# A change to a kernel

A Trainium2 kernel in raw Bass. Each change is traced through the code before it is run; then its result is given, and at the end why.

## The inputs

From the reference program:

~~~python
D_MODEL = 1024
BATCH = 1
SEQ = 1024
DEPTH = 2
DEC_BATCH = 8
DEC_SEQ = 1
PAST_LEN = 256
PAGE_SIZE = 128
N_A_LAYERS = DEPTH // 2
N_B_LAYERS = DEPTH - N_A_LAYERS
HG_HEADS = 8
HG_DK = D_MODEL // HG_HEADS
HG_DV = D_MODEL // HG_HEADS
CHUNK = 64
DA_HEADS = 4
DA_HEAD_DIM = D_MODEL // (2 * DA_HEADS)
Q_BLOCK = 128
N_BUCKETS = 32
MAX_DISTANCE = 128
D_FF = ((-(-8 * D_MODEL // 3)) + 255) // 256 * 256
EPS = 1e-6
kernel_name = 'yoco_hgrn2_diffattn_decode_step'
_drawn_inputs = setup_inputs
def setup_inputs(seed: int = 0) -> dict:
    key = jax.random.key(seed)
    ks = jax.random.split(key, 26)
    n_pages = PAST_LEN // PAGE_SIZE
    n_used = DEC_BATCH * n_pages
    n_pool = n_used + max(1, n_used // 4)
    f32 = jnp.float32
    def nrm(k, shape, scale):
        return jax.random.normal(k, shape, f32) * scale
    def gain(k, shape):
        return 1.0 + 0.02 * jax.random.normal(k, shape, f32)
    kv_shape = (n_pool, PAGE_SIZE, DA_HEADS, 2 * DA_HEAD_DIM)
    page_table = jax.random.permutation(ks[5], n_pool)[:n_used].reshape(DEC_BATCH, n_pages).astype(jnp.int32)
    return {
        'x_prompt': nrm(ks[0], (BATCH, SEQ, D_MODEL), 1.0),
        'x_sample': nrm(ks[1], (DEC_BATCH, DEC_SEQ, D_MODEL), 1.0),
        'cache_k': nrm(ks[2], kv_shape, 1.0),
        'cache_v': nrm(ks[3], kv_shape, 1.0),
        'state_hgrn': nrm(ks[4], (N_A_LAYERS, DEC_BATCH, HG_HEADS, HG_DK, HG_DV), 0.3),
        'page_table': page_table,
        'w_in_a': nrm(ks[6], (N_A_LAYERS, D_MODEL, 4 * D_MODEL), D_MODEL ** -0.5),
        'lower_bound': nrm(ks[7], (N_A_LAYERS + 1, D_MODEL), 0.1),
        'gnorm_a': gain(ks[8], (N_A_LAYERS, D_MODEL)),
        'w_out_a': nrm(ks[9], (N_A_LAYERS, D_MODEL, D_MODEL), D_MODEL ** -0.5),
        'w_q_b': nrm(ks[10], (N_B_LAYERS, D_MODEL, D_MODEL), D_MODEL ** -0.5),
        'lambda_q1': nrm(ks[11], (N_B_LAYERS, DA_HEAD_DIM), 0.1),
        'lambda_k1': nrm(ks[12], (N_B_LAYERS, DA_HEAD_DIM), 0.1),
        'lambda_q2': nrm(ks[13], (N_B_LAYERS, DA_HEAD_DIM), 0.1),
        'lambda_k2': nrm(ks[14], (N_B_LAYERS, DA_HEAD_DIM), 0.1),
        'subln_b': gain(ks[15], (N_B_LAYERS, 2 * DA_HEAD_DIM)),
        'w_out_b': nrm(ks[16], (N_B_LAYERS, D_MODEL, D_MODEL), D_MODEL ** -0.5),
        'kv_norm': gain(ks[17], (D_MODEL,)),
        'w_kv': nrm(ks[18], (D_MODEL, 2 * D_MODEL), D_MODEL ** -0.5),
        'rel_bias': nrm(ks[19], (N_BUCKETS, DA_HEADS), 0.5),
        'norm_mix': gain(ks[20], (DEPTH, D_MODEL)),
        'norm_ffn': gain(ks[21], (DEPTH, D_MODEL)),
        'w_gate_up': nrm(ks[22], (DEPTH, D_MODEL, 2 * D_FF), D_MODEL ** -0.5),
        'w_down': nrm(ks[23], (DEPTH, D_FF, D_MODEL), D_FF ** -0.5),
        'norm_final': gain(ks[24], (D_MODEL,)),
    }
def setup_inputs(seed=0):
    import zlib
    import numpy as np
    out = dict(_drawn_inputs(seed))
    spreads = {}
    factors = {'gnorm_a': 4.17,
     'lambda_q2': 64.0,
     'lambda_k2': 29.721,
     'subln_b': 28.805,
     'kv_norm': 2.875,
     'norm_ffn': 2.76,
     'norm_final': 7.886,
     'lambda_q1': 2.81}
    for name, (base, spread) in spreads.items():
        noise = np.random.default_rng([zlib.crc32(name.encode()), seed]).standard_normal(out[name].shape)
        drawn = base * np.exp(spread * noise) if base else spread * noise
        out[name] = __import__('jax').numpy.asarray(drawn.astype(out[name].dtype))
    for name, factor in factors.items():
        out[name] = (out[name] * factor).astype(out[name].dtype)
    return out
~~~

## The kernel

This version passes the check below. Parts that the changes do not touch are left out, as marked.

~~~python
import math
from contextlib import ExitStack
import numpy as np
import concourse.bass as bass
from concourse import mybir
F32 = mybir.dt.float32
F32R = mybir.dt.float32r
BF16 = mybir.dt.bfloat16
I32 = mybir.dt.int32
U16 = mybir.dt.uint16
ALU = mybir.AluOpType
ACT = mybir.ActivationFunctionType
AX = mybir.AxisListType.X
P = 128
D = 1024
C = D // P
SEQ = 1024
NB = SEQ // P
DEC = 8
T = SEQ + DEC
# ... lines 21 to 51 left out
def build(nc, i, o):
    ctx = ExitStack()
    with ctx:
# ... lines 55 to 65 left out
        xh_at = cursor[0]
        XH = place("act_hi", [P, C, T], F32R)
        xl_at = cursor[0]
        XL = place("act_lo", [P, C, T], F32R)
        XH32 = at("act_hi_scratch", [P, C, T], F32, xh_at)
        XL32 = at("act_whole", [P, C, T], F32, xl_at)
        WST = place("w_stage", [P, SLAB])
        w_slots_at = cursor[0]
        WH = [place(f"w_hi{s}", [P, SLAB], F32R) for s in range(2)]
        WL = [place(f"w_lo{s}", [P, SLAB], F32R) for s in range(2)]
        rs_at = cursor[0]
        RS = place("rstd", [P, T])
        ident = place("ident", [P, P])
        ones = place("ones", [P, P])
        pick = place("pick", [P, 16])
        CT = place("vectors", [P, 80])
        lbv = place("lower_bound_cols", [P, C])
        oml = place("one_minus_lb", [P, C])
        tmp8 = place("tmp8", [P, 3 * C])
        lam = place("lam", [P, 8])
        epst = place("eps_col", [P, 1])
        lnt = place("ln_table", [P, 1])
        c31 = place("far_bias", [P, AH])
        stat = place("stats", [P, 2, 8])
        s0e = place("eps_s0_squared", [P, AH, NB])
        ms = place("mean_square", [P, NB])
        rfac = place("row_factor", [P, NB])
        frs = place("final_rstd", [P, NB + 1])
        KS = place("k_sample", [P, C, DEC])
        VSF = place("v_sample", [P, C, DEC])
        QS = place("q_sample", [P, C, DEC])
        PT = place("page_ids", [1, DEC * NPG], I32)
        arena = (cursor[0] + 63) // 64 * 64
        assert arena + 65536 <= nc.sbuf_usable_end, (arena, nc.sbuf_usable_end)
        PS = ctx.enter_context(nc.psum_tensor("ps", [P, 8, 512], F32))
        x_spill = nc.dram_tensor("x_spill", (P, C * T), F32, kind="Internal").ap()
        o_spill = nc.dram_tensor("o_spill", (P, C * T), F32, kind="Internal").ap()
        q_rows = nc.dram_tensor("q_sample_rows", (DEC, D), F32, kind="Internal").ap()
        dist_rows = nc.dram_tensor("dist_rows", (AH, 384), F32, kind="Internal").ap()
        IO_BEFORE = (NB + 1, 0)
        def sem(name):
            return ctx.enter_context(nc.semaphore(name))
        w_hi = sem("w_hi")
        w_scaled = sem("w_scaled")
        w_split = sem("w_split")
# ... lines 111 to 117 stand in the diff
        whole_ready = sem("whole_ready")
        norm_sq = sem("norm_sq")
        hi_ready = sem("hi_ready")
        x_spilled = sem("x_spilled")
        norm_acc = sem("norm_acc")
        proj_full = sem("proj_full")
        proj_free = sem("proj_free")
        ffn_down_full = sem("ffn_down_full")
        ffn_silu = sem("ffn_silu")
        ffn_prod = sem("ffn_prod")
        ffn_gu_full = sem("ffn_gu_full")
        ffn_h_ready = sem("ffn_h_ready")
        ffn_down_free = sem("ffn_down_free")
        ffn_hh = sem("ffn_hh")
        hg_free = sem("hg_free")
        hg_full = sem("hg_full")
        hg_f_ready = sem("hg_f_ready")
        hg_k_ready = sem("hg_k_ready")
        hg_diag_full = sem("hg_diag_full")
        hg_qp_ready = sem("hg_qp_ready")
        hg_tot = sem("hg_tot")
        hg_p_full = sem("hg_p_full")
        hg_spread_done = sem("hg_spread_done")
        hg_s_ready = sem("hg_s_ready")
        hg_vt_full = sem("hg_vt_full")
        hg_vt_ready = sem("hg_vt_ready")
        hg_kst_full = sem("hg_kst_full")
        hg_kst_ready = sem("hg_kst_ready")
        hg_kv_full = sem("hg_kv_full")
        hg_state_ready = sem("hg_state_ready")
        hg_state_out = sem("hg_state_out")
        hg_o_full = sem("hg_o_full")
        hg_o_copied = sem("hg_o_copied")
        hg_vb_full = sem("hg_vb_full")
        s0_in = sem("s0_in")
        hg_s0f = sem("hg_s0f")
        hg_s1_ready = sem("hg_s1_ready")
        s1_out = sem("s1_out")
        hg_os_full = sem("hg_os_full")
        hg_os_copied = sem("hg_os_copied")
        hg_osq = sem("hg_osq")
        hg_on_full = sem("hg_on_full")
        hg_oln = sem("hg_oln")
        hg_ors = sem("hg_ors")
        hg_on = sem("hg_on")
# ... lines 163 to 234 left out
        xs_in = sem("xs_in")
# ... lines 236 to 238 left out
        vec_full = sem("vec_full")
        lam_full = sem("lam_full")
        ys_full = sem("ys_full")
        vec_ready = sem("vec_ready")
        vec_exp = sem("vec_exp")
        vec_step = sem("vec_step")
        chunk_in = [sem(f"chunk_in{c}") for c in range(C)]
        io_full = [sem(f"io_full{s}") for s in range(2)]
        io_copied = [sem(f"io_copied{s}") for s in range(2)]
# ... lines 248 to 269 left out
        xs = part("x_stage", [P, NB, D])
        xss = part("x_stage_sample", [DEC, D])
# ... lines 272 to 365 left out
        LAST_ROWS_A = [(), (), (0,), (2,), (4,), (6,), (), ()]
        LAST_ROWS_B = [(), (), (1,), (3,), (5,), (7,), (), ()]
        SCORES_MID = {1: 0, 3: 3, 5: 6}
        SCORES_END = {1: 1, 2: 2, 3: 4, 4: 5, 5: 7}
        LAST = (AH - 1) * NB
        EARLY_ROWS = 6
        FILL_A = [(4,), (6,), (8,), (10,), (11,), (12,), (13,), (15,)]
        FILL_B = [(5,), (7,), (9,), (), (), (), (14,), ()]
        WOB_TILES = ([(s, 2 * s + m, t) for s in range(4) for m in range(2) for t in range(2)]
                     + [(s, (2 * s + m) % C, 2) for s in range(2, 6) for m in range(2)])
        def rows_a(h, n):
            return () if h == 0 else (LAST_ROWS_A if h == AH - 1 else ROWS_A)[n]
        def rows_b(h, n):
            return () if h == 0 else (LAST_ROWS_B if h == AH - 1 else ROWS_B)[n]
        def fills(table, h, n):
            return [12 * h + r for r in table[n] if 12 * h + r < 12 * AH]
        def block_span(b):
            return slice(b * P, T if b == NB - 1 else (b + 1) * P)
        @block.sync
        def _(sp):
            def slab(n, parts):
                sp.wait_ge(w_split, n + OPENED)
                for dst, src in parts:
                    sp.dma_start(dst, src).then_inc(w_staged, 16)
            st8 = WST[:].rearrange("p (k m n) -> p k m n", k=C, m=2)
            w_in = i["w_in_a"][0].rearrange("(k p) n -> p k n", p=P)
            wd_st = WST[:].rearrange("p (k n) -> p k n", k=2)
            def square(n0, count, wmat, start=0):
                src = wmat.rearrange("(k p) n -> p k n", p=P)
                st = WST[:].rearrange("p (k n) -> p k n", k=C)
                with sp.Fori(start, count) as j:
                    slab(j + n0, [(st[:, 4 * u:4 * u + 4, :], src[:, 4 * u:4 * u + 4, bass.ds(j * 256, 256)])
                                  for u in range(2)])
            def ffn(n0, l):
                gu = i["w_gate_up"][l].rearrange("(k p) n -> p k n", p=P)
                dn = i["w_down"][l].rearrange("(j k p) n -> j p k n", k=2, p=P)
                def gate_up(n, c):
                    slab(n, [(st8[:, :, u, :], gu[:, :, bass.ds(c * P + u * DFF, P)]) for u in range(2)])
                def down(n, j):
                    slab(n, [(wd_st[:, u:u + 1, :], dn[bass.ds(j, 1), :, u:u + 1, :].squeeze(0))
                             for u in range(2)])
                gate_up(n0, 0)
                gate_up(n0 + 1, 1)
                with sp.Fori(0, NPAIR - 1) as j:
                    gate_up(j * 3 + n0 + 2, j * 2 + 2)
                    gate_up(j * 3 + n0 + 3, j * 2 + 3)
# ... lines 412 to 420 stand in the diff
                                     for u in range(2)])
            def out_early(n0, wmat, start, count):
                src = wmat.rearrange("(k p) n -> p k n", p=P)
                st = WST[:].rearrange("p (k n) -> p k n", k=C)
                with sp.Fori(start, count) as j:
                    slab(j + n0, [(st[:, 3 * u:3 * u + 3, :], src[:, 3 * u:3 * u + 3, bass.ds(j * 256, 256)])
                                  for u in range(2)])
            def out_late(n, wmat):
                src = wmat.rearrange("(k p) n -> p k n", p=P)
                slab(n, [(wd_st[:, u:u + 1, :], src[:, EARLY + u:EARLY + u + 1, :]) for u in range(2)])
            out_early(S_WOA, i["w_out_a"][0], 0, 4)
            out_late(S_WOA + 4, i["w_out_a"][0])
            ffn(S_F0, 0)
            square(S_Q, 4, i["w_q_b"][0])
            w_kv = i["w_kv"].rearrange("(k p) n -> p k n", p=P)
            w_out_b = i["w_out_b"][0].rearrange("(k p) n -> p k n", p=P)
            st = WST[:].rearrange("p (k n) -> p k n", k=C)
            def columns(n, src, c0):
                slab(n, [(st[:, 4 * u:4 * u + 4, :], src[:, 4 * u:4 * u + 4, c0:c0 + 256]) for u in range(2)])
            for h in range(AH):
                columns(S_KV + 2 * h, w_kv, 256 * h)
                columns(S_KV + 2 * h + 1, w_kv, D + 256 * h)
            columns(S_WOB, w_out_b, 0)
            kc = i["cache_k"].rearrange("n t h d -> n t (h d)")
            vc = i["cache_v"].rearrange("n t h d -> n t (h d)")
            def page(cache, dst, signal, b, g):
                pid = sp.value_load(PT[0:1, 2 * b + g:2 * b + g + 1], min_val=0, max_val=i["cache_k"].shape[0] - 1)
                sp.dma_start(dst[:], cache[bass.ds(pid, 1)].squeeze(0)).then_inc(signal, 16)
            def query(b):
                sp.dma_start(QBC[b % 2][:], bass.AP(q_rows.tensor, b * D, [[0, P], [1, D]])).then_inc(dq_in[b % 2], 16)
            def v_pages(b):
                for g in range(NPG):
                    page(vc, VPG[b % 4][g], v_page_in[b % 4], b, g)
            sp.wait_ge(pt_in, 16)
            sp.wait_ge(dq_stored, 16)
            sp.wait_ge(at_av_full, 3 * NB + OPENED)
            sp.wait_ge(v_out[0], 16 * 12)
            sp.wait_ge(kv_turned, 36)
            query(0)
            for b in range(DEC):
                if b:
                    sp.wait_ge(pg_scored, b + OPENED)
                page(kc, KPG[0], k_page_in, b, 0)
                if b:
                    sp.wait_ge(d_halves, b)
# ... lines 466 to 471 left out
            sp.wait_ge(at_av_full, AH * NB + OPENED)
            sp.wait_ge(v_out[1], 16 * 12)
            v_pages(0)
            v_pages(1)
            sp.wait_ge(pg_scored, DEC + OPENED)
            sp.wait_ge(d_halves, DEC)
# ... lines 478 to 480 left out
            for b in range(4, DEC):
                sp.wait_ge(pv_full, b - 3)
# ... lines 483 to 487 left out
            for b in range(NB):
                sp.wait_ge(io_copied[0], IO_BEFORE[0] + b + 1)
                sp.wait_ge(io_copied[1], IO_BEFORE[1] + b + 1)
                sp.dma_start(y_rows[b], YT[b][:]).then_inc(y_out[b % 2], 16)
            sp.wait_ge(io_copied[0], IO_BEFORE[0] + NB + 1)
            sp.dma_start(o["y_sample"].rearrange("b a d -> (b a) d"), YS[:]).then_inc(y_out[0], 16)
            sp.wait_ge(y_out[0], 16 * (NB // 2 + 1))
            sp.wait_ge(y_out[1], 16 * NB // 2)
        @block.gpsimd
        def _(pool):
# ... lines 498 to 504 left out
            step(g.memset(ident[:], 0.0))
            step(g.affine_select(out=ident[:], in_=ident[:], compare_op=ALU.not_equal, fill=1.0, base=0,
                                 pattern=[[-1, P]], channel_multiplier=1))
            step(g.memset(ones[:], 1.0))
# ... lines 509 to 524 left out
            def split(n, cols=SLAB, gain=None):
# ... lines 526 to 544 left out
                for part in parts:
                    last = g.tensor_tensor(hi[:, part], WST[:, part], ones[:, 0:1].to_broadcast([P, quarter]), ALU.mult)
# ... lines 547 to 573 left out
        def _(pe):
# ... lines 575 to 587 left out
            def norm_sum(ph):
                pe.wait_ge(norm_acc, (nth(ph) + 1) * (C - 1))
                pe.matmul(PS[:, 6, :], ones[:], RS[:, 0:512], start=True, stop=True)
                pe.matmul(PS[:, 7, :], ones[:], RS[:, 512:SEQ], start=True, stop=True).then_inc(late_ss_full, 1)
            def norm_sum_sample(ph):
                pe.wait_ge(late_ln, 2 * LATE.index(ph) + 1)
                pe.matmul(PS[:, 6, 0:DEC], ones[:], RS[:, SEQ:T], start=True, stop=True).then_inc(late_ss_full, 1)
# ... lines 595 to 633 left out
                            if m == 0 and t == 0:
                                pe.wait_ge(ffn_down_full, downs * 24 + F * 12 + OPENED)
                                retire(ffn_gu_full, c * 6 + F * 6)
                def down(p, par, slot, n, before):
                    pe.wait_ge(w_split, n + 1 + OPENED)
                    pe.wait_ge(ffn_h_ready, p * 6 + (F * 3 + 6))
                    wh = WH[slot][:].rearrange("p (k n) -> p k n", k=2)
                    wl = WL[slot][:].rearrange("p (k n) -> p k n", k=2)
                    for m in range(C):
                        for t in range(NT):
                            q = 3 * m + t
                            pe.wait_ge(ffn_down_free, p * 24 + (F * 12 + q + 1))
                            for k in range(2):
                                last = split_product(PS[:, 6 + q % 2, 0:TS], wh[:, k, m * P:(m + 1) * P],
                                                     wl[:, k, m * P:(m + 1) * P], HH[par][:, k, tile(t)],
                                                     HL[par][:, k, tile(t)], k == 0, k == 1)
                            last.then_inc(ffn_down_full, 1)
                            if q == 0:
                                retire(*before)
                gate_up(0, n0 % 2, n0, 0, first=True)
                gate_up(1, (n0 + 1) % 2, n0 + 1, 0)
                for j in range((NPAIR - 1) // 2):
                    for u in range(2):
                        n = n0 + 2 + 3 * u
                        gate_up(j * 4 + 2 * u + 2, n % 2, j * 6 + n, j * 2 + u)
                        gate_up(j * 4 + 2 * u + 3, (n + 1) % 2, j * 6 + n + 1, j * 2 + u)
                        down(j * 2 + u, u, (n + 2) % 2, j * 6 + n + 2,
                             (ffn_gu_full, j * 24 + (F * 6 + 12 * u + 24)))
                down(NPAIR - 1, (NPAIR - 1) % 2, (n0 + 3 * NPAIR - 1) % 2, n0 + 3 * NPAIR - 1,
                     (ffn_down_full, F * 12 + 24 * (NPAIR - 1) + OPENED))
            pe.sem_inc(ffn_down_free, 2)
            pe.sem_inc(proj_free, 6)
            pe.sem_inc(w_used, 1)
            pe.wait_ge(consts, 1)
            for b in range(NB):
                pe.wait_ge(chunk_in[b], 16)
                if b > 2:
                    pe.wait_ge(io_copied[0], b - 2)
                for c in range(C):
                    last = pe.transpose(PS[:, 2 * (b % 3) + c // 4, c % 4 * P:(c % 4 + 1) * P], xs[:, b, c * P:(c + 1) * P], ident[:])
                last.then_inc(io_full[0], 1)
            pe.wait_ge(vec_in, 16 * 11)
            pe.transpose(PS[:, 7, 0:78], RS[0:78, 0:P], ident[0:78, 0:78]).then_inc(vec_full, 1)
            pe.wait_ge(xs_in, 16)
            pe.wait_ge(io_copied[0], 6)
            for c in range(C):
# ... lines 680 to 692 stand in the diff
                pe.wait_ge(hg_free, idx + 1)
                group(s, m, t, t).then_inc(hg_full, 1)
                if m == 0 and t == 0:
                    retire(hg_full, idx)
            def hg_part(h, q):
                s, m, t = q // 6, q // 3 % 2, q % 3
                hg_group(h * 2 + s, s, m, t, h * 12 + q)
            def hg_norm(h):
                pe.wait_ge(hg_osq, h + 1)
                pe.wait_ge(hg_state_ready, (h + 1) * NB)
                for t in range(NT):
                    last = pe.matmul(PS[:, 5 + t, 0:TS], ones[:], RS[:, tile(t)], start=True, stop=True)
                last.then_inc(hg_on_full, 1)
            def hg_turn_v(h):
                pe.wait_ge(hg_free, h * 12 + 15)
                pe.wait_ge(hg_state_ready, h * NB)
                pe.wait_ge(hg_oln, h)
                for b in range(NB):
                    last = pe.transpose(PS[:, 5 + b // 4, (b % 4) * P:(b % 4 + 1) * P], V[:, b * P:(b + 1) * P], ident[:])
                    if b % 4 == 3:
                        last.then_inc(hg_vt_full, 1)
            def hg_diagonal(h):
                pe.wait_ge(hg_free, h * 12 + 6)
                pe.wait_ge(hg_k_ready, h + 1)
                pe.wait_ge(hg_o_copied, h * 2)
                for c in range(NB):
                    cs = slice(c * P, (c + 1) * P)
                    last = pe.matmul(PS[:, 3 + c // 4, (c % 4) * P:(c % 4 + 1) * P], K[h % 2][:, cs], Q[h % 2][:, cs],
                                     start=True, stop=True)
                last.then_inc(hg_diag_full, 1)
            def hg_level(h, l):
                half = LEVELS[l] // 2
                if l:
                    pe.wait_ge(hg_spread_done, h * NL + l)
                else:
                    pe.wait_ge(hg_qp_ready, h + 1)
                pe.wait_ge(hg_s_ready, h * (NL + 1) + max(l, 1))
                q = Q[h % 2][:, 0:SEQ].rearrange("p (c n u m) -> p c n u m", c=NB, u=2, m=half)
                for c in range(NB):
                    last = pe.matmul(PS[:, 3 + l % 2, c * 64:(c + 1) * 64], K[h % 2][:, c * P:(c + 1) * P], q[:, c, :, 1, :],
                                     start=True, stop=True)
                last.then_inc(hg_p_full, 1)
            def hg_spread_v(h):
                pe.wait_ge(hg_vt_ready, h * 2 + 2)
                for b in range(DEC):
                    last = pe.matmul(PS[:, 5 + b // 4, (b % 4) * P:(b % 4 + 1) * P],
                                     V[:, SEQ + b:SEQ + b + 1].to_broadcast([P, P]), ident[:], start=True, stop=True)
                last.then_inc(hg_vb_full, 1)
            def hg_turn_k(h):
                pe.wait_ge(hg_spread_done, (h + 1) * NL)
                pe.wait_ge(hg_s1_ready, (h + 1) * DEC)
                for c in range(NB):
                    last = pe.transpose(PS[:, 5 + c // 4, (c % 4) * P:(c % 4 + 1) * P], K[h % 2][:, c * P:(c + 1) * P], ident[:])
# ... lines 746 to 894 left out
            def kv_turn(g):
# ... lines 896 to 903 left out
                for b in range(3 if t < 2 else 2):
                    src = KTB[h % 2][:, u, (3 * t + b) * P:(3 * t + b + 1) * P] if u < 2 else VF[u - 2][:, b * P:(b + 1) * P]
                    last = pe.transpose(PS[:, 2, b * P:(b + 1) * P], src, ident[:])
# ... lines 907 to 926 left out
            def at_turn_weights(i):
# ... lines 928 to 930 left out
                for j in range(n + 1):
                    last = pe.transpose(PS[:, 3 + j // 4, (j % 4) * P:(j % 4 + 1) * P], PB[:, 2 * (i % 2), j * P:(j + 1) * P], ident[:])
# ... lines 933 to 941 left out
            def at_turn_rows(i, bank=2, before=0, at=0):
# ... lines 943 to 946 left out
                for c in range(2):
                    last = pe.transpose(PS[:, bank, at + c * P:at + (c + 1) * P], QA[:, 2 * h + c, n * P:(n + 1) * P], ident[:])
# ... lines 949 to 954 left out
            for m in range(C):
                last = pe.transpose(PS[0:DEC, 5 + m // 4, (m % 4) * P:(m % 4 + 1) * P], QS[:, m, :], ident[:])
# ... lines 957 to 988 left out
            def d_logits():
                pe.wait_ge(pg_scored, DEC + OPENED)
                pe.wait_ge(d_halves, DEC)
                for g in range(NPG):
                    pe.transpose(PS[0:64, 3, g * P:(g + 1) * P], STS[:, g, :], ident[:])
                pe.wait_ge(d_dve, D_DVE["prod"])
                pe.matmul(PS[0:64, 3, PAST:PAST + 1], DPR[:], ones[:, 0:1], start=True, stop=True).then_inc(d_pe, 1)
# ... lines 996 to 998 left out
            def d_turn_weights():
                pe.wait_ge(d_dve, D_DVE["weights"])
                for g in range(NPG):
                    pe.transpose(PS[:, 5, g * 64:(g + 1) * 64], DLG[:, g * P:(g + 1) * P], ident[0:64, 0:64])
                pe.wait_ge(d_dve, D_DVE["diag"])
                pe.matmul(PS[:, 6, 0:64], ones[0:64, :], DDG[:], start=True, stop=True).then_inc(d_pe, 1)
            def d_new_rows(s):
# ... lines 1006 to 1008 left out
                for m in range(C):
                    last = pe.transpose(PS[0:DEC, 5 + m // 4, (m % 4) * P:(m % 4 + 1) * P], (KS, VSF)[s][:, m, :], ident[:])
# ... lines 1011 to 1017 left out
            def d_turn_values():
                pe.wait_ge(d_act, D_ACT["rows"])
                for m in range(C):
                    last = pe.transpose(PS[:, 7, m * DEC:(m + 1) * DEC], OR[:, m * P:(m + 1) * P], ident[0:DEC, 0:DEC])
                last.then_inc(d_pe, 1)
            def d_sums():
                pe.wait_ge(d_act, D_ACT["sq"])
                pe.matmul(PS[:, 3, 0:64], ones[:], DSQ[:].rearrange("p c b -> p (c b)"), start=True,
# ... lines 1026 to 1057 left out
                elif w == 5:
                    d_new_rows(1)
                if 3 <= w <= 10:
                    d_value(w - 3)
                elif w == 11:
                    d_turn_values()
                    pe.wait_ge(pv_full, DEC)
                    pe.sem_inc(w_used, 2)
                elif w == 12:
                    d_sums()
            ffn("f1", S_F1)
            def fin_turn(b):
                for u in range(2):
                    if b >= 2:
                        pe.wait_ge(io_copied[u], IO_BEFORE[u] + b - 1)
                    for c in range(4):
                        last = pe.transpose(PS[:, 4 + 2 * u + b % 2, c * P:(c + 1) * P],
                                            XL32[:, 4 * u + c, b * P:(b + 1) * P], ident[:])
                    last.then_inc(io_full[u], 1)
            pe.wait_ge(norm_acc, (nth("fin") + 1) * (C - 1) - 1)
            pe.wait_ge(norm_sq, 4 * C)
            for b in range(NB + 1):
                dst, span = PS[0:P if b < NB else DEC, 3, b:b + 1], slice(b * P, min(T, (b + 1) * P))
                pe.matmul(dst, RS[:, span], ones[:, 0:1], start=True, stop=False)
                last = pe.matmul(dst, SQ[:, (C - 1) % SQN, span], ones[:, 0:1], start=False, stop=True)
            last.then_inc(fin_ss_full, 1)
            pe.wait_ge(fin_ready, C)
            for b in range(NB):
                fin_turn(b)
            for u in range(2):
                for c in range(4):
                    last = pe.transpose(PS[0:DEC, u, c * P:(c + 1) * P], XL32[:, 4 * u + c, SEQ:T], ident[:])
            last.then_inc(ys_full, 1)
        @block.scalar
        def _(act):
            a = nc.scalar
            for signal in (at_at, at_o, hg_state_out):
                act.sem_inc(signal, 1)
            rows = [("norm_mix", 0, 16), ("norm_ffn", 16, 16), ("kv_norm", 32, 8), ("norm_final", 40, 8),
                    ("gnorm_a", 48, 8), ("lower_bound", 56, 16), ("subln_b", 72, 2), ("lambda_q1", 74, 1),
                    ("lambda_k1", 75, 1), ("lambda_q2", 76, 1), ("lambda_k2", 77, 1)]
            for name, r, n in rows:
                src = bass.AP(i[name].tensor, 0, [[P, n], [1, P]])
                act.dma_start(RS[r:r + n, 0:P], src).then_inc(vec_in, 16)
            act.dma_start(PT[:], bass.AP(i["page_table"].tensor, 0, [[DEC * NPG, 1], [1, DEC * NPG]])).then_inc(pt_in, 16)
# ... lines 1103 to 1119 stand in the diff
            act.wait_ge(lam_full, 1)
            a.activation(lam[:, 0:2], PS[:, 5, 0:2], ACT.Exp).then_inc(vec_exp, 1)
            def late_norm(ph):
                a.activation(lnt[:], epst[:], ACT.Ln)
                act.wait_ge(late_ss_full, 2 * LATE.index(ph) + 1)
                a.activation(RS[:, 0:SEQ], PS[:, 6:8, :].rearrange("p u n -> p (u n)"), ACT.Ln, bias=epst[:],
                             scale=1.0 / D).then_inc(late_ln, 1)
                act.wait_ge(late_ss_full, 2 * LATE.index(ph) + 2)
                a.activation(RS[:, SEQ:T], PS[:, 6, 0:DEC], ACT.Ln, bias=epst[:], scale=1.0 / D).then_inc(late_ln, 1)
                act.wait_ge(late_ln, 2 * LATE.index(ph) + 2)
                a.activation(RS[:], RS[:], ACT.Exp, scale=-0.5).then_inc(late_rs, 1)
            def square(ph, m):
                if m >= SQN:
                    act.wait_ge(norm_acc, nth(ph) * (C - 1) + 1)
                a.activation(SQ[:, m % SQN, :], X[:, m, :], ACT.Square).then_inc(norm_sq, 1)
            def finish_projection(ph, norm_ph, gain):
                for m in range(C):
                    act.wait_ge(proj_free, m * 3 + (groups_before(ph) + 9))
                    if m >= EARLY:
                        act.wait_ge(proj_full, groups_before(ph) + 24 + OPENED)
                    a.activation(XH[:, m, :], X[:, m, :], ACT.Copy, scale=vec(gain)[:, m:m + 1]).then_inc(hi_ready, 1)
                    square(norm_ph, m)
            def finish_last():
                for m in range(C):
                    act.wait_ge(ffn_down_free, m * 3 + (2 * NPAIR * 12 + 24 * (NPAIR - 1) + 5))
                    square("fin", m)
                    a.activation(XL32[:, m, :], X[:, m, :], ACT.Copy, scale=vec(G_FIN)[:, m:m + 1]).then_inc(fin_ready, 1)
            def finish_first():
                for m in range(C):
                    act.wait_ge(ffn_down_free, m * 3 + (24 * (NPAIR - 1) + 5))
                    act.dma_start(x_spill[:, m * T:(m + 1) * T], X[:, m, :]).then_inc(x_spilled, 16)
                    a.copy(XH[:, m, :], X[:, m, :]).then_inc(hi_ready, 1)
                    square("kv", m)
            def split_hi(ph):
                for c in range(C):
                    act.wait_ge(whole_ready, whole_before(ph) + c + 1)
                    a.copy(XH[:, c, :], XL32[:, c, :]).then_inc(hi_ready, 1)
            split_hi("mix0")
            act.wait_ge(consts, 2)
            act.wait_ge(lb_ready, 1)
            state_in = i["state_hgrn"][0].rearrange("b h k v -> h k b v")
            state_out = o["new_state_sample"][0].rearrange("b h k v -> h k b v")
            def hg_evacuate(h, q):
                r, t = q // 3, q % 3
                if t == 0:
# ... lines 1165 to 1175 left out
                dst, func = ((Q[h % 2], ACT.Silu), (G[h % 2], ACT.Silu), (F, ACT.Sigmoid), (V, ACT.Copy))[r]
                act.wait_ge(hg_full, h * 12 + q + 1)
                a.activation(dst[:, tile(t)], PS[:, t, 0:TS], func).then_inc(hg_free, 1)
            def hg_gates(h):
                act.wait_ge(hg_free, h * 12 + 12)
                a.activation(F[:], F[:], ACT.Identity, scale=oml[:, h:h + 1], bias=lbv[:, h:h + 1]).then_inc(hg_f_ready, 1)
# ... lines 1182 to 1185 left out
                a.activation(K[h % 2][:], F[:], ACT.Identity, scale=-1.0, bias=ones[:, 0:1]).then_inc(hg_k_ready, 1)
            rs3 = RS[:].rearrange("p (t n) -> p t n", t=NT)
            def hg_rstd(h):
                act.wait_ge(hg_on_full, h + 1)
                a.activation(rs3, PS[:, 5:8, 0:TS], ACT.Ln, bias=epst[:], scale=1.0 / P).then_inc(hg_oln, 1)
                act.wait_ge(hg_oln, h + 1)
                a.activation(RS[:], RS[:], ACT.Exp, scale=-0.5).then_inc(hg_ors, 1)
# ... lines 1193 to 1197 left out
            def hg_head(h, more):
                if not more:
                    act.wait_ge(hg_o_out, 16 * EARLY)
                    for c in range(EARLY):
                        act.dma_start(XL32[:, c, :], o_spill[:, c * T:(c + 1) * T]).then_inc(chunk_in[c], 16)
# ... lines 1203 to 1219 left out
                if not more:
                    for c in range(EARLY):
                        act.wait_ge(chunk_in[c], 32)
                        woa_hi(c, XL32[:, c, :])
                    act.wait_ge(hg_o_out, 16 * (EARLY + 1))
                    act.dma_start(XL32[:, EARLY, :], o_spill[:, EARLY * T:(EARLY + 1) * T]).then_inc(chunk_in[EARLY], 16)
# ... lines 1226 to 1256 left out
            act.wait_ge(chunk_in[EARLY], 32)
            woa_hi(EARLY, XL32[:, EARLY, :])
# ... lines 1259 to 1338 left out
            def at_square(i):
# ... lines 1340 to 1342 left out
                a.activation(OSQ[:].rearrange("p (c n) -> p c n", c=2), QA[:, 2 * h:2 * h + 2, n * P:(n + 1) * P], ACT.Square,
                             scale=1.0 / 16, accum_out=ms[:, n:n + 1]).then_inc(at_ms, 1)
            def at_factor(k, cols=slice(0, NB)):
# ... lines 1346 to 1348 left out
                a.activation(rfac[:, cols], rfac[:, cols], ACT.Exp, scale=-0.5).then_inc(at_rstd, 1)
            def at_gain(i, bank=2, turned=0, at=0):
                h, n = i // NB, i % NB
                act.wait_ge(at_ot_turned, max(i + 1, turned) + OPENED)
                for c in range(2):
                    last = a.activation(QA[:, 2 * h + c, n * P:(n + 1) * P], PS[:, bank, at + c * P:at + (c + 1) * P],
                                        ACT.Copy, scale=lam[:, 4 + c:5 + c])
# ... lines 1356 to 1359 left out
            def x_reload(c):
# ... lines 1361 to 1363 left out
                act.dma_start(X[:, c, :], x_spill[:, c * T:(c + 1) * T]).then_inc(chunk_in[c], 16)
            def d_half(b):
                act.wait_ge(d_products, b + 1)
                for m in range(C):
                    r = m % 2 * 32 + m // 2 * DEC + b
                    last = a.activation(KPG[1][:, m * P:(m + 1) * P], KPG[1][:, m * P:(m + 1) * P], ACT.Copy, accum_out=STS[:, 1, r:r + 1])
# ... lines 1370 to 1442 left out
            a.activation(DRS[:], DRS[:], ACT.Ln, bias=epst[:], scale=1.0 / 256).then_inc(d_act, 1)
            act.wait_ge(d_act, D_ACT["rstd"])
            a.activation(DRS[:], DRS[:], ACT.Exp, scale=-0.5).then_inc(d_act, 1)
# ... lines 1446 to 1453 left out
                if j > 3:
                    act.wait_ge(norm_acc, nth("ffn1") * (C - 1) + j - 3)
                dst = SQF[:, (j - 1) % 3, :] if j else PS[:, 6:8, :].rearrange("p u n -> p (u n)")
                a.activation(dst, X[:, (j + 4) % C, 0:SEQ], ACT.Square).then_inc(norm_sq, 1)
            a.activation(SQS[:], X[:, :, SEQ:T], ACT.Square).then_inc(d_act, 1)
            for m in range(C):
                a.activation(XH[:, m, :], X[:, m, :], ACT.Copy, scale=vec(G_FFN1)[:, m:m + 1]).then_inc(hi_ready, 1)
            late_norm("ffn1")
            ffn("f1")
            finish_last()
            a.activation(lnt[:], epst[:], ACT.Ln)
            act.wait_ge(fin_ss_full, 1)
            a.activation(frs[:, 0:NB], PS[:, 3, 0:NB], ACT.Ln, bias=epst[:], scale=1.0 / D)
            a.activation(frs[0:DEC, NB:NB + 1], PS[0:DEC, 3, NB:NB + 1], ACT.Ln, bias=epst[0:DEC, :], scale=1.0 / D).then_inc(fin_ln, 1)
            act.wait_ge(fin_ln, 1)
            a.activation(frs[:, 0:NB], frs[:, 0:NB], ACT.Exp, scale=-0.5)
            a.activation(frs[0:DEC, NB:NB + 1], frs[0:DEC, NB:NB + 1], ACT.Exp, scale=-0.5).then_inc(fin_rs, 1)
            act.wait_ge(fin_rs, 1)
            for b in range(NB):
                act.wait_ge(io_full[0], IO_BEFORE[0] + b + 1)
                a.activation(YT[b][:, 0:512], PS[:, 4 + b % 2, :], ACT.Copy, scale=frs[:, b:b + 1]).then_inc(io_copied[0], 1)
            act.wait_ge(ys_full, 1)
            a.activation(YS[:], PS[0:DEC, 0:2, :].rearrange("p u n -> p (u n)"), ACT.Copy, scale=frs[0:DEC, NB:NB + 1]).then_inc(io_copied[0], 1)
        @block.vector
        def _(dve):
            v = nc.vector
            for signal in (at_logits, at_ot, pg_scored):
                dve.sem_inc(signal, 1)
            k = [0]
            def step(ins):
                k[0] += 1
                ins.then_inc(vec_step, 1)
                dve.wait_ge(vec_step, k[0])
            for b in range(NB):
                dve.wait_ge(io_full[0], b + 1)
                pair = 2 * (b % 3)
                v.tensor_copy(X[:, :, b * P:(b + 1) * P],
                              PS[:, pair:pair + 2, :].rearrange("p u (c n) -> p (u c) n", n=P)).then_inc(io_copied[0], 1)
            dve.wait_ge(vec_full, 1)
            step(v.tensor_copy(CT[:, 0:78], PS[:, 7, 0:78]))
            v.tensor_tensor(lam[:, 6:7], CT[:, 74:75], CT[:, 75:76], ALU.mult)
            v.tensor_tensor(lam[:, 7:8], CT[:, 76:77], CT[:, 77:78], ALU.mult).then_inc(vec_ready, 1)
            step(v.tensor_scalar(lam[:, 4:6], CT[:, SUBLN:SUBLN + 2], 1.0 - LAM_INIT, None, ALU.mult))
            step(v.tensor_tensor(tmp8[:, 8:16], vec(LB0), vec(LB1), ALU.max))
            v.tensor_tensor(tmp8[:, 0:8], vec(LB0), tmp8[:, 8:16], ALU.subtract)
# ... lines 1499 to 1508 stand in the diff
            step(v.tensor_tensor(XL32[:, :, SEQ:T], XL32[:, :, SEQ:T], PS[:, 4, 0:DEC].unsqueeze(1).to_broadcast([P, C, DEC]),
                                 ALU.mult))
            factor = PS[:, 6:8, :].rearrange("p u n -> p (u n)")
            def mix_rest(c):
                dve.wait_ge(hi_ready, c + 1)
                v.tensor_tensor(XL[:, c, :], XL32[:, c, :], XH[:, c, :], ALU.subtract).then_inc(operand_split, 1)
            for c in range(C):
                v.scalar_tensor_tensor(out=XL32[:, c, 0:SEQ], in0=factor, scalar=vec(G_MIX0)[:, c:c + 1], in1=X[:, c, 0:SEQ],
                                       op0=ALU.mult, op1=ALU.mult).then_inc(whole_ready, 1)
                if c:
                    mix_rest(c - 1)
            mix_rest(C - 1)
            dve.wait_ge(vec_exp, 1)
            step(v.tensor_tensor(tmp8[:, 8:16], tmp8[:, 0:8], tmp8[:, 16:24], ALU.add))
            step(v.reciprocal(tmp8[:, 8:16], tmp8[:, 8:16]))
            step(v.tensor_tensor(lbv[:], tmp8[:, 0:8], tmp8[:, 8:16], ALU.mult))
            v.tensor_scalar(oml[:], lbv[:], -1.0, 1.0, ALU.mult, ALU.add).then_inc(lb_ready, 1)
            dve.wait_ge(vec_exp, 2)
            step(v.tensor_tensor(lam[:, 2:3], lam[:, 0:1], lam[:, 1:2], ALU.subtract))
            step(v.tensor_scalar(lam[:, 3:4], lam[:, 2:3], -1.0, -LAM_INIT, ALU.mult, ALU.add))
            dve.wait_ge(consts, 2)
            def sum_square(ph, c):
                dve.wait_ge(norm_sq, nth(ph) * C + c + 1)
                if nth(ph) or c > 1:
                    dve.wait_ge(norm_acc, nth(ph) * (C - 1) + c - 1)
                v.tensor_tensor(RS[:], SQ[:, 0, :] if c == 1 else RS[:], SQ[:, c % SQN, :], ALU.add).then_inc(norm_acc, 1)
            def out_rest(ph, c, src):
                dve.wait_ge(hi_ready, hi_before(ph) + c + 1)
                v.tensor_tensor(XL[:, c, :], src, XH[:, c, :], ALU.subtract).then_inc(operand_split, 1)
            def out_add(first, count, full, free):
                for g in range(first, first + count):
                    m, t = g // 3, g % 3
                    dve.wait_ge(full, g + 1)
                    v.tensor_tensor(X[:, m, tile(t)], X[:, m, tile(t)], PS[:, t, 0:TS], ALU.add).then_inc(free, 1)
            def operand_rest(norm_ph, gain, m):
                dve.wait_ge(hi_ready, hi_before(norm_ph) + m + 1)
                v.scalar_tensor_tensor(out=XL[:, m, :], in0=X[:, m, :], scalar=vec(gain)[:, m:m + 1], in1=XH[:, m, :],
                                       op0=ALU.mult, op1=ALU.subtract).then_inc(operand_split, 1)
            def finish_projection(ph, norm_ph, gain):
                base = groups_before(ph)
                for m in range(C):
                    for t in range(NT):
                        q = NT * m + t
                        dve.wait_ge(proj_full, base + q + 1 + OPENED)
                        v.tensor_tensor(X[:, m, tile(t)], X[:, m, tile(t)], PS[:, q % 6, 0:TS], ALU.add).then_inc(proj_free, 1)
# ... lines 1554 to 1614 left out
            def hg_head(h, last=False):
# ... lines 1616 to 1622 left out
                for l in range(NL):
# ... lines 1624 to 1629 left out
                    if last and l < 3:
                        for c in (2 * l, 2 * l + 1):
                            woa_rest(c, XL32[:, c, :])
# ... lines 1633 to 1645 left out
            woa_rest(EARLY, XL32[:, EARLY, :])
# ... lines 1647 to 1754 left out
            def at_weights(i):
# ... lines 1756 to 1762 left out
                v.tensor_scalar(st[:, 5:6], st[:, 4:5], st[:, 2 + e0:3 + e0], lam[:, 3:4], ALU.mult, ALU.mult).then_inc(at_small, 1)
# ... lines 1764 to 1783 left out
            def d_prepare():
# ... lines 1785 to 1790 left out
                step(v.tensor_copy(DST[32:64, 3:4], lam[32:64, 3:4]))
# ... lines 1792 to 1857 left out
            def wob_add(w):
# ... lines 1859 to 1861 left out
                dve.wait_ge(chunk_in[m], 48 if m < C - 1 else 32)
# ... lines 1863 to 1874 left out
            v.tensor_scalar(DDG[:], ident[0:64, 0:64], DLG[:, PAST:PAST + 1], None, ALU.mult).then_inc(d_dve, 1)
# ... lines 1876 to 1902 left out
            for c in range(2):
                last = v.scalar_tensor_tensor(out=rows(DG[:], c), in0=rows(DO[:], c), scalar=lam[:, 4 + c:5 + c],
# ... lines 1905 to 1927 left out
            for b in range(NB):
                dve.wait_ge(io_full[1], IO_BEFORE[1] + b + 1)
                v.tensor_scalar(YT[b][:, 512:1024], PS[:, 6 + b % 2, :], frs[:, b:b + 1], None, ALU.mult).then_inc(io_copied[1], 1)
_INS = ["x_prompt", "x_sample", "cache_k", "cache_v", "state_hgrn", "page_table", "w_in_a", "lower_bound",
# ... lines 1932 to 1953 left out
~~~

## The check

Each version is built for the chip and then run in the instruction-level simulator with its race detector on. The run must end, and the outputs must be finite and agree with the reference within bounds. A version can fail by a data race, a semaphore race, a deadlock, NaN or inf, wrong values, a read of memory that it has not written, or a refusal by the build. The simulator fills memory that was never written with NaN and refuses most reads of bytes that still belong to an earlier tile.

## Change 1, to the kernel above

~~~diff
--- before.py
+++ after.py
@@ -111,7 +111,6 @@
         w_staged = sem("w_staged")
         w_used = sem("w_used")
         x_squared = sem("x_squared")
-        x_diag = sem("x_diag")
         lb_ready = sem("lb_ready")
         norm_ss_full = sem("norm_ss_full")
         operand_split = sem("operand_split")
@@ -412,9 +411,10 @@
                     down(j * 3 + n0 + 4, j)
                 down(n0 + 3 * NPAIR - 1, NPAIR - 1)
             x_rows = i["x_prompt"].rearrange("a (b p) d -> (a b) p d", p=P)
-            for b in range(NB):
+            sp.dma_start(xs[:, 0, :], x_rows[0]).then_inc(chunk_in[0], 16)
+            sp.dma_start(xss[:], i["x_sample"].rearrange("b a d -> (b a) d")).then_inc(xs_in, 16)
+            for b in range(1, NB):
                 sp.dma_start(xs[:, b, :], x_rows[b]).then_inc(chunk_in[b], 16)
-            sp.dma_start(xss[:], i["x_sample"].rearrange("b a d -> (b a) d")).then_inc(xs_in, 16)
             with sp.Fori(0, HEADS) as h:
                 for s in range(2):
                     slab(h * 2 + s, [(st8[:, :, u, :], w_in[:, :, bass.ds(h * P + IN_ORDER[2 * s + u] * D, P)])
@@ -680,13 +680,15 @@
                 last = pe.transpose(PS[:, 4, c * DEC:(c + 1) * DEC], xss[:, c * P:(c + 1) * P], ident[0:DEC, 0:DEC])
             last.then_inc(io_full[0], 1)
             pe.wait_ge(vec_ready, 1)
-            pe.matmul(PS[:, 5, 0:2], ones[:], lam[:, 6:8], start=True, stop=True).then_inc(lam_full, 1)
             for b in range(NB):
-                pe.wait_ge(x_diag, b + 1)
+                pe.wait_ge(x_squared, NB + 4 + b)
                 pe.matmul(PS[:, 6 + b // 4, b % 4 * P:(b % 4 + 1) * P], ones[:], XL32[:, C - 1, b * P:(b + 1) * P],
                           start=True, stop=True)
-            pe.wait_ge(x_diag, NB + 1)
+            pe.wait_ge(x_squared, 2 * NB + 4)
+            pe.wait_ge(io_copied[0], NB + 1)
             pe.matmul(PS[:, 4, 0:DEC], ones[0:DEC, :], XL32[0:DEC, C - 1, SEQ:T], start=True, stop=True).then_inc(norm_ss_full, 1)
+            pe.wait_ge(vec_ready, 1)
+            pe.matmul(PS[:, 5, 0:2], ones[:], lam[:, 6:8], start=True, stop=True).then_inc(lam_full, 1)
             pe.wait_ge(consts, 2)
             def hg_group(n_slab, s, m, t, idx):
                 pe.wait_ge(w_split, n_slab + 1 + OPENED)
@@ -1103,17 +1105,25 @@
             act.dma_start(c31[:], bass.AP(i["rel_bias"].tensor, (NBUCKET - 1) * AH, [[0, P], [1, AH]])).then_inc(c31_in, 16)
             act.wait_ge(consts, 1)
             a.activation(lnt[:], epst[:], ACT.Ln)
-            for b in range(NB):
+            def square_rows(b):
                 act.wait_ge(chunk_in[b], 16)
                 a.activation(XH32[:, b, 0:SEQ], xs[:, b, :], ACT.Square, accum_out=frs[:, b:b + 1]).then_inc(x_squared, 1)
+            square_rows(0)
+            square_rows(1)
             act.wait_ge(xs_in, 16)
             a.activation(XL32[0:DEC, 0, 0:SEQ], xss[:], ACT.Square, accum_out=frs[0:DEC, NB:NB + 1]).then_inc(x_squared, 1)
+            for b in range(2, NB):
+                square_rows(b)
             act.wait_ge(x_squared, NB + 1)
             a.activation(frs[:, 0:NB], frs[:, 0:NB], ACT.Ln, bias=epst[:], scale=1.0 / D)
             a.activation(frs[0:DEC, NB:NB + 1], frs[0:DEC, NB:NB + 1], ACT.Ln, bias=epst[0:DEC, :], scale=1.0 / D).then_inc(x_squared, 1)
             act.wait_ge(x_squared, NB + 2)
             a.activation(frs[:, 0:NB], frs[:, 0:NB], ACT.Exp, scale=-0.5)
             a.activation(frs[0:DEC, NB:NB + 1], frs[0:DEC, NB:NB + 1], ACT.Exp, scale=-0.5).then_inc(x_squared, 1)
+            act.wait_ge(x_squared, NB + 3)
+            for b in range(NB):
+                a.activation(XL32[:, C - 1, b * P:(b + 1) * P], ident[:], ACT.Copy, scale=frs[:, b:b + 1]).then_inc(x_squared, 1)
+            a.activation(XL32[0:DEC, C - 1, SEQ:T], ident[0:DEC, 0:DEC], ACT.Copy, scale=frs[0:DEC, NB:NB + 1]).then_inc(x_squared, 1)
             act.wait_ge(vec_ready, 2)
             a.activation(tmp8[:, 0:8], tmp8[:, 0:8], ACT.Exp)
             a.activation(tmp8[:, 16:24], tmp8[:, 16:24], ACT.Exp).then_inc(vec_exp, 1)
@@ -1499,10 +1509,6 @@
             v.tensor_tensor(tmp8[:, 16:24], vec(LB1), tmp8[:, 8:16], ALU.subtract).then_inc(vec_ready, 1)
             dve.wait_ge(io_full[0], NB + 1)
             v.tensor_copy(X[:, :, SEQ:T], PS[:, 4, 0:64].rearrange("p (c n) -> p c n", c=C)).then_inc(io_copied[0], 1)
-            dve.wait_ge(x_squared, NB + 3)
-            for b in range(NB):
-                v.tensor_scalar(XL32[:, C - 1, b * P:(b + 1) * P], ident[:], frs[:, b:b + 1], None, ALU.mult).then_inc(x_diag, 1)
-            v.tensor_scalar(XL32[0:DEC, C - 1, SEQ:T], ident[0:DEC, 0:DEC], frs[0:DEC, NB:NB + 1], None, ALU.mult).then_inc(x_diag, 1)
             dve.wait_ge(io_copied[0], NB + 1)
             dve.wait_ge(norm_ss_full, 1)
             step(v.tensor_tensor(XL32[:, :, SEQ:T], X[:, :, SEQ:T], vec(G_MIX0).unsqueeze(2).to_broadcast([P, C, DEC]), ALU.mult))
~~~

### Trace

1. The diff, hunk by hunk.
   - Semaphore `x_diag` is deleted.
   - SP: the DMA of `xss` (`xs_in`) moves from after the eight row loads to after row block 0. The targets `xs`, `xss` and the signals `chunk_in[b]`, `xs_in` are unchanged.
   - PE: the lambda matmul (bank 5, columns 0:2, `lam_full`) moves behind the norm matmuls. The waits on `x_diag` become waits on `x_squared` at NB+4+b and 2·NB+4, plus one on `io_copied[0]` at NB+1.
   - ACT: the squares are reordered to 0, 1, sample, 2..7. Nine new Copy activations write `XL32[:, C-1, ...]`.
   - DVE: the nine `tensor_scalar` diagonal writes and their wait on `x_squared` are removed.

2. SP hunk. Does anything depend on the sample arriving last? The two printed waiters are ACT and PE, both `wait_ge(xs_in, 16)`, and one DMA adds 16. Each `chunk_in[b]` still gets its single 16 here, including b=0 outside the loop and b=1..7 inside it. Each load has its own semaphore apart from later reuse, so DMA completion order plays no part. The later reload waits for 32 are unchanged in count.

3. ACT counts on `x_squared`.
   - Squares: row 0 gives 1, row 1 gives 2, sample gives 3, rows 2..7 give 4..9.
   - `act.wait_ge(x_squared, NB + 1)` is 9, so all nine `accum_out` columns are complete before Ln.
   - The second Ln gives 10 and the wait is for NB+2 = 10. The second Exp gives 11 and the new wait is for NB+3 = 11.
   - The first Ln and the first Exp carry no increment. The Trainium skill gives ScalarE's queue as strict FIFO, and the counted instruction stands behind the uncounted one.
   - The diagonal copies give 12..19 for b=0..7, and the sample copy gives 20.

4. Is the per-partition scale read stale? `scale=frs[:, b:b + 1]` follows Exp on the same engine, which is exactly the hazard that the Trainium skill's VectorE page warns of for a ScalarE `scale` operand. The line `act.wait_ge(x_squared, NB + 3)` lies between, and the eleventh increment comes with the last Exp. For b=0 one more instruction (the sample Exp) also stands between writer and reader. That closes it.

5. Operands of the new copies. `ident[:]` is [128,128] F32 and the destination slice is 128 columns of an F32 view. The sample form is [8,8] into `XL32[0:DEC, C-1, SEQ:T]`, 8 columns, with scale [8,1]. All are SBUF, start at partition 0 and are legal for ScalarE. Copy with a pointer scale computes ident·frs: frs on the diagonal and finite·0 = 0 elsewhere, the same values that the removed multiply gave. Copy is one of the filler functions in every table set.

6. Is `ident` written before ACT reads it? Formerly DVE reached it after `io_full`, so through PE. ACT has `act.wait_ge(consts, 1)` ahead of all this. PE's own first use of `ident` stands directly behind `pe.wait_ge(consts, 1)`. The Pool lines that increment `consts` are left out, but both engines rest on the same threshold, and `ident` is built in Pool's first printed steps.

7. Old contents of chunk 7 of `XL32`. ACT's scratch square writes `XL32[0:DEC, 0, 0:SEQ]`, chunk 0, so there is no overlap. The row squares write `XH32`, a separate placement. ACT can now write chunk 7 before PE has finished the transposes of `xs`. Could `xs` share bytes with it? `XL` is placed before `arena`, and `xs` and `xss` come from `part`, whose body is left out; the printed `arena` starts above the last placed tensor. Nothing printed makes them overlap.

8. PE reads of the diagonals. For b=0 it waits for 8+4+0 = 12, which is diagonal 0. For b=3 it waits for 15, diagonal 3; for b=7, 19, diagonal 7. The sample wait of 2·8+4 = 20 is the sample copy. Each wait matches its producer exactly. All increments of `x_squared` come from ACT in order, so no other engine can meet a threshold.

9. Banks 6 and 7. Once the DVE diagonals are gone, does anything still order the read of bank 7 in `step(v.tensor_copy(CT[:, 0:78], PS[:, 7, 0:78]))` before the matmul for b=4? Formerly `x_diag` implied it. PE keeps `pe.wait_ge(vec_ready, 1)` before the loop. DVE raises `vec_ready` to 1 on the `lam[:, 7:8]` product, which follows the `step` that waits for the CT copy to complete. The read is done. Prompt transposes use pairs 0-1, 2-3 and 4-5 only, so banks 6 and 7 have no other reader.

10. Bank 4. The sample transposes put 64 columns there, and DVE copies them to `X[:, :, SEQ:T]` with the ninth increment of `io_copied[0]`. The removed `x_diag` at NB+1 gave the order, as that write stood behind the copy on DVE. Now `pe.wait_ge(io_copied[0], NB + 1)` = 9 stands just before the `PS[:, 4, 0:DEC]` matmul. DVE gives 8 for the blocks and 1 for the sample, so 9 means the copy is done. This was the likeliest omission, and the line is present.

11. Bank 5 and the moved lambda matmul. Its last earlier users are blocks 2 and 5, and block 5's copy is count 6 of `io_copied[0]`; PE has passed 9. While it writes bank 5, DVE may read banks 4, 6 and 7, which are different banks. The reader, `a.activation(lam[:, 0:2], PS[:, 5, 0:2], ACT.Exp)`, waits for `lam_full`. Later use of bank 5 in `hg_turn_v` waits for `hg_free` 15 or more, which is not reached without increments that ACT issues behind that Exp. `lam[:, 6:8]` is ready by `vec_ready` 1; column 6 is written by the DVE instruction in front of the signalling one.

12. DVE after the removal. It overwrites `XL32[:, :, SEQ:T]` and later `XL32[:, c, 0:SEQ]`. Are these ordered after ACT's new writes and its scratch square? DVE waits for `norm_ss_full` at 1. PE raises that on the sample matmul, after waiting for `x_squared` 20. Count 20 covers every ACT write, and the Trainium skill says matmuls complete in program order, so PE's reads of the diagonals and its writes of banks 6 and 7 are finished as well. The chain ACT, PE, DVE is complete.

13. Cycles. ACT reaches count 20 needing only DMAs and `consts`. PE's waits need `io_copied` 6 and 9, and `vec_ready` 1; DVE supplies these from `io_full` and `vec_full`, all issued earlier on PE. Before those points DVE waits on neither `norm_ss_full` nor `vec_exp`. ACT's `vec_ready` 2 needs only DVE. ACT's `lam_full` now needs PE past count 20, which ACT has already given. No cycle exists.

14. The name `x_diag`: its printed declaration, increments and waits are all gone. Lines left out cannot be inspected, but nothing printed uses it.

15. Weighing: the orders that the removed DVE block carried included the CT read of bank 7, the bank 4 copy, the scale after Exp, and the overwrite of `XL32`, chunk 0 with the scratch square as well as chunk 7. Each has a printed line. The riskiest new access is the sample matmul into bank 4, closed by `pe.wait_ge(io_copied[0], NB + 1)`. The forecast is that the version passes.

Verdict before the run: it passes the check (chance of passing: 93 in 100).

### Result

The version passed the check. It also gave the right result on a Trainium2 chip.

## Why change 1 passed

A near version failed with a data race:

~~~text
PsumBankConflict: PSUM bank conflict (core 0): PE WRITE(ps) and the earlier DVE READ(ps) both use PSUM bank 7, partitions 0-31, and nothing orders them: the earlier instruction is DVE instruction #9 and engine PE is only synchronized with DVE instructions through #6.
Prior Instruction I-23238 : DVE TensorCopy wait:S[vec_full]>=1 out=[dt.float32@vectors_63_set:[[80, 128], [1, 78]]] in=[dt.float32@ps_set+3584:[[4096, 128], [1, 78]]]  update:S[vec_step]++1
[cut]
~~~

From that version to this one:

~~~diff
--- before.py
+++ after.py
@@ -680,4 +680,5 @@
                 last = pe.transpose(PS[:, 4, c * DEC:(c + 1) * DEC], xss[:, c * P:(c + 1) * P], ident[0:DEC, 0:DEC])
             last.then_inc(io_full[0], 1)
+            pe.wait_ge(vec_ready, 1)
             for b in range(NB):
                 pe.wait_ge(x_squared, NB + 4 + b)
@@ -685,4 +686,5 @@
                           start=True, stop=True)
             pe.wait_ge(x_squared, 2 * NB + 4)
+            pe.wait_ge(io_copied[0], NB + 1)
             pe.matmul(PS[:, 4, 0:DEC], ones[0:DEC, :], XL32[0:DEC, C - 1, SEQ:T], start=True, stop=True).then_inc(norm_ss_full, 1)
             pe.wait_ge(vec_ready, 1)
~~~

In the kernel before the change two semaphores gave this order: `x_diag`, raised by the removed DVE block, and `vec_ready`, which PE awaited for the lambda matmul ahead of the loop. The near version has neither ahead of the loop. PE's norm matmuls for b=4 to 7 write PSUM bank 7, and DVE reads that bank in `step(v.tensor_copy(CT[:, 0:78], PS[:, 7, 0:78]))`. The new waits on `x_squared` are met by ACT alone and say nothing of DVE.

The line that keeps it right is `pe.wait_ge(vec_ready, 1)` before the loop. DVE raises it on the `lam[:, 7:8]` product, behind the `step` that waits for the CT copy.

The near version lacks that line ahead of the loop; its `vec_ready` wait comes after the norm matmuls. Its message fits by count: eight block copies make the CT copy DVE instruction #9, and PE is synchronized only through #6, which is `pe.wait_ge(io_copied[0], 6)`. The PE write is not printed by id; it is likely the b=4 matmul, the first of these into bank 7.

The near version also lacks `pe.wait_ge(io_copied[0], NB + 1)`, which orders the bank 4 copy before the sample matmul. The message does not reach that pair, so its failure alone is not run.

The rule comes from the message, and the Trainium skill's PSUM page agrees: a TensorE write and a VectorE read of one bank and quadrant must be ordered.

The trace in hindsight. The forecast was right. Step 9 decided it: it names the bank 7 read and the `vec_ready` line that the near version's message confirms. Step 10 closes bank 4 by the right count, 8 + 1 = 9.

Step 9 has one false phrase, "banks 6 and 7 have no other reader": `factor = PS[:, 6:8, :]` is read by DVE in the eight `scalar_tensor_tensor` instructions. They stand behind `dve.wait_ge(norm_ss_full, 1)`, so the verdict holds. Its "Formerly `x_diag` implied it" is incomplete: the kept `pe.wait_ge(vec_ready, 1)` already gave that order before the change.

Steps 6, 7 and 14 rested partly on left-out lines (the `consts` increments, the body of `part`, unseen uses of `x_diag`); the passing run settles them for the simulator. Step 15 calls the bank 4 matmul the riskiest access, while the failure shown was at bank 7.

To carry over. When work moves from one engine to another and a semaphore goes with it, list every earlier access of the old engine that its wait also ordered, PSUM bank reads included, and find the line that now orders each.
